# A change to a kernel

A Trainium2 kernel in Tile. Each change is traced through the code before it is run; then its result is given, and at the end why.

## The inputs

From the reference program:

~~~python
D_MODEL = 1024
BATCH = 1
SEQ = 512
DEPTH = 1
HEAD_DIM = 64
D_MIX = D_MODEL
A_HEADS = D_MIX // 2 // HEAD_DIM
A_KV = A_HEADS // 4
B_HEADS = D_MIX // 2 // HEAD_DIM
B_KV = B_HEADS // 4
D_A = A_HEADS * HEAD_DIM
D_B = B_HEADS * HEAD_DIM
KV_A = A_KV * HEAD_DIM
KV_B = B_KV * HEAD_DIM
N_HEADS_TOTAL = A_HEADS + B_HEADS
SWA_WINDOW = 128
ATTN_BLOCK = 128
CMP_LEN = 32
CMP_STRIDE = 16
CMP_HIDDEN = 256
SEL_LEN = 64
SEL_TOPK = 16
NSA_WINDOW = 512
NSA_Q_CHUNK = 32
N_NSA_BRANCHES = 3
N_BUCKETS = 32
MAX_DISTANCE = 128
FORCE_BONUS = 1e4
EPS = 1e-6
PROJ_SIZES = (D_A, KV_A, KV_A, D_A,
              D_B, KV_B, KV_B, KV_B, KV_B, KV_B, KV_B, D_B, B_HEADS * N_NSA_BRANCHES)
D_PROJ = sum(PROJ_SIZES)
DEPTH_2 = 2
GRID_W = 64
CTX_LEN = 256
N_MIXERS = 4
NORM_EPS = 1e-6
ROPE_THETA = 10000.0
BLOCK = 128
NEG_INF = -1e30
DIFF_HEADS = D_MODEL // (2 * HEAD_DIM)
DIFF_V_DIM = 2 * HEAD_DIM
DIFF_QK_WIDTH = 2 * DIFF_HEADS * HEAD_DIM
DIFF_V_WIDTH = DIFF_HEADS * DIFF_V_DIM
def setup_inputs(seed=0):
    out = dict(first_inputs(seed))
    for name, value in second_inputs(seed + 1).items():
        if name != "x":
            out[name + "_2"] = value
    return out
def setup_inputs(seed=0):
    import zlib
    import numpy as np
    out = dict(_drawn_inputs(seed))
    spreads = {}
    factors = {'b_ada': 8.0,
     'norm_gain': 5.069,
     'b_nsa_gate': 8.0,
     'q_gain_a': 8.0,
     'k_gain_a': 8.0,
     'sinks': 30.008,
     'q_gain_b': 8.0,
     'k_gain_cmp': 8.0,
     'k_gain_sel': 8.0,
     'k_gain_win': 8.0,
     'cmp_pos_k': 8.0,
     'w_cmp_k1': 4.762,
     'w_cmp_k2': 4.931,
     'rel_bias': 3.548,
     'diff_q_norm_2': 8.0,
     'diff_k_norm_2': 8.0,
     'diff_lam_q1_2': 64.0,
     'diff_lam_k1_2': 64.0,
     'diff_lam_q2_2': 8.0,
     'diff_lam_k2_2': 8.0,
     'diff_subln_2': 30.443,
     'norm2_2': 8.0}
    for name, (base, spread) in spreads.items():
        noise = np.random.default_rng([zlib.crc32(name.encode()), seed]).standard_normal(out[name].shape)
        drawn = base * np.exp(spread * noise) if base else spread * noise
        out[name] = jnp.asarray(drawn.astype(out[name].dtype))
    for name, factor in factors.items():
        out[name] = (out[name] * factor).astype(out[name].dtype)
    return out
~~~

## The kernel

This version passes the check below. Parts that the changes do not touch are left out, as marked.

~~~python
import math
from contextlib import ExitStack
import numpy as np
import concourse.bass as bass
import concourse.tile as tile
import concourse.bacc as bacc
from concourse import mybir
from concourse.bass_utils import run_bass_kernel_spmd
from concourse.masks import make_identity
F32 = mybir.dt.float32
F32R = mybir.dt.float32r
AF = mybir.ActivationFunctionType
OP = mybir.AluOpType
PSUM = bass.MemoryType.PSUM
T = 512
TC = 256
D = 1024
KT = D // 128
# ... lines 19 to 21 left out
LAM0 = 0.8 - 0.6 * math.exp(0.0)
FFT = 22
NRAW = 3
def _tiles(w):
    k, n = w.shape
    return np.ascontiguousarray(
        w.reshape(k // 128, 128, n // 128, 128).transpose(2, 1, 0, 3).reshape(n // 128, 128, k))
def _ftiles(w):
    return np.ascontiguousarray(w.T.reshape(w.shape[1] // 128, 128, w.shape[0]))
def _chunks(w, n):
    k, m = w.shape
    return np.ascontiguousarray(w.reshape(8 // n, n, 128, m).transpose(0, 2, 1, 3).reshape(8 // n, 128, n * m))
def _cols(v):
    return v.reshape(-1, 128).T
def _pair_heads(w, axis):
    w = np.moveaxis(w, axis, 0)
    s = w.shape
    w = w.reshape((2, 4, 64) + s[1:]).swapaxes(0, 1).reshape(s)
    return np.moveaxis(w, 0, axis)
VEC = [
# ... lines 42 to 50 stand in the diff
    VOFF[_n] = (_o, _w)
    _o += _w
VW = _o + (_o & 1)
def _bucket(n):
    n = np.maximum(n, 0)
    nf = np.maximum(n, 1).astype(np.float32)
    large = 16 + (np.log(nf / np.float32(16)) / np.float32(math.log(8.0)) * np.float32(16)).astype(np.int32)
# ... lines 58 to 70 stand in the diff
    mask[:8, (u < 0) | (u >= 128)] = NEG
    mask[8:, u < 0] = NEG
    rows = (np.arange(T) // 64).astype(np.float32)
    cols = (np.arange(T) % 64).astype(np.float32)
    inv = (np.float32(10000.0) ** (-np.arange(16, dtype=np.float32) / np.float32(16))).astype(np.float32)
    ar = rows[None, :] * inv[:, None]
    ac = cols[None, :] * inv[:, None]
    ang = np.concatenate([ar, ar, ac, ac], 0)
# ... lines 79 to 86 stand in the diff
    g = {k: f(v) for k, v in i.items()}
    a = {}
    a["xT"] = np.ascontiguousarray(g["x"][0].T.reshape(KT, 128, T).transpose(1, 0, 2).reshape(128, KT * T))
    a["cxT"] = np.ascontiguousarray(g["ctx_2"][0].T.reshape(KT, 128, TC).transpose(1, 0, 2).reshape(128, KT * TC))
    a["c1"] = g["c"].reshape(D)
    a["c2"] = g["c_2"].reshape(D)
    a["cc"] = g["c_ctx_2"].reshape(D)
    a["wada"] = _ftiles(g["w_ada"][0])
    a["wada2"] = np.concatenate([_ftiles(g["ada_w_2"][0]), _ftiles(g["ada_w_2"][1])], 0)
    w = g["w_in"][0]
    pts = np.cumsum([512, 128, 128, 512, 512, 128, 128, 128, 128, 128, 128, 512, 24])[:-1]
    qa, ka, va, za, qb, kc, vc, ks, vs, kw, vw, zb, gb = np.split(w, pts, axis=1)
    ph = lambda m: _pair_heads(m, 1)
    a["win"] = _tiles(np.concatenate([kc, vc, ph(za), ph(zb)], 1))
    a["wqv"] = np.concatenate([ph(qa), va, vs, vw, gb], 1).reshape(8, 128, 920)
    a["wk"] = _chunks(np.concatenate([ka, ks, kw], 1), 2)
    a["wqb"] = np.concatenate([_chunks(ph(qb)[:, :256], 4), _chunks(ph(qb)[:, 256:], 4)], 0)
    wo = g["w_out"][0]
    a["wout"] = _tiles(np.concatenate([_pair_heads(wo[:512], 0), _pair_heads(wo[512:], 0)], 0))
    for n, src in (("w1k", "w_cmp_k1"), ("w1v", "w_cmp_v1")):
        m = g[src][0].reshape(4, 4, 128, 256)
        a[n] = np.ascontiguousarray(m.transpose(0, 2, 1, 3).reshape(4, 128, 1024))
    k2 = g["w_cmp_k2"][0].reshape(2, 128, 64)
    v2 = g["w_cmp_v2"][0].reshape(2, 128, 64)
    a["w2"] = np.ascontiguousarray(
# ... lines 112 to 120 stand in the diff
        m = g["ffn_w_gate_up_2"][l]
        t = _tiles(m).reshape(2, FFT, 128, 1024)
        gu.append(t.transpose(1, 0, 2, 3).reshape(2 * FFT, 128, 1024))
        d = g["ffn_w_down_2"][l]
        d = np.concatenate([d, np.zeros((24 * 128 - d.shape[0], D), d.dtype)], 0)
        dn.append(np.concatenate([_tiles(d[s * 1024:(s + 1) * 1024]) for s in range(3)], 0))
    a["gu"] = np.ascontiguousarray(np.concatenate(gu, 0))
    a["dn"] = np.ascontiguousarray(np.concatenate(dn, 0))
    a["scin"] = _tiles(g["sc_w_in_2"][0])
    a["scout"] = _tiles(g["sc_w_out_2"][0])
    two = lambda v: np.concatenate([v, v])[:, None]
    swap = lambda v: v.reshape(2, 2, 16)[:, ::-1].reshape(64)
    row = lambda v: np.broadcast_to(v.reshape(1, -1), (128, v.size))
    pos = lambda v: v.reshape(16, 128).T
    v = {
        "norm_gain": _cols(g["norm_gain"][0]), "b_ada": _cols(g["b_ada"][0]),
        "ada_b_2": _cols(g["ada_b_2"].reshape(-1)), "norm1_2": _cols(g["norm1_2"].reshape(-1)),
        "norm2_2": _cols(g["norm2_2"].reshape(-1)),
        "gqa": two(g["q_gain_a"][0]), "gka": two(g["k_gain_a"][0]), "gqb": two(g["q_gain_b"][0]),
# ... lines 140 to 152 stand in the diff
    a["vec"] = vec
    a.update(_consts())
    return {k: np.ascontiguousarray(x) for k, x in a.items()}
class Prog:
    def __init__(self, tc, aps, out, dbg=None):
        self.tc, self.nc, self.a, self.out, self.dbg = tc, tc.nc, aps, out, dbg or {}
    def v(self, name, j=0, n=None):
        o, w = VOFF[name]
        return self.vec[:, o + j:o + j + (w if n is None else n)]
    def load(self, dst, src):
        self.nc.sync.dma_start(dst, src)
    def dump(self, name, ap):
        if name in self.dbg:
            self.nc.sync.dma_start(self.dbg[name], ap)
# ... lines 167 to 177 stand in the diff
        nc = self.nc
        whi, wlo = self.weight(src, n)
        self.background(self.rate)
        res = []
        for x in xs:
            ps = self.pm.tile([128, 512], F32, name="m")
            res.append(ps)
        for x, ps in zip(xs, res):
            o = ps[:, :x[0][0].shape[-1]]
            for k in range(kt):
                st = whi[:, k * 128:(k + 1) * 128]
                nc.tensor.matmul(o, st, x[k][0], start=k == 0, stop=False)
                nc.tensor.matmul(o, st, x[k][1], start=False, stop=False)
# ... lines 191 to 201 stand in the diff
    def spread(self, r, w, heads):
        nc = self.nc
        b = self.pt.tile([128, 512], F32, name="t")
        for tt in range(w // 128):
            n = 128 // heads
            for h in range(heads):
                st = r[:, heads * tt + h:heads * tt + h + 1].to_broadcast([128, n])
                nc.tensor.matmul(b[n * h:n * h + n, tt * 128:(tt + 1) * 128], st, self.ident, start=True, stop=True)
        return b[:, :w]
    def temps(self, es, t, raw):
        self.tmp = es.enter_context(self.tc.tile_pool(name="tmp", bufs=t))
        self.nraw = raw
    def t(self):
        return self.tmp.tile([128, 512], F32, name="t", tag="t")
    def sq(self):
        return self.tmp.tile([128, 512], F32, name="sq", tag="sq", bufs=2)
    def raw(self):
        return self.tmp.tile([128, 512], F32, name="raw", tag="raw", bufs=self.nraw)
    def mod_jobs(self, wname, t0, n, cb, bias, out, alloc=None):
        def job(j):
            raw = alloc() if alloc else self.wp.tile([128, 1024], F32, name="wraw", tag="wraw", bufs=NRAW)
            self.load(raw, self.a[wname][t0 + j])
            self.nc.vector.tensor_tensor_reduce(raw, raw, cb, 1.0, bias[:, j:j + 1], OP.mult, OP.add,
                                                out[:, j:j + 1])
        return [lambda j=j: job(j) for j in range(n)]
    def background(self, n=1):
        for _ in range(min(n, len(self.bg))):
            self.bg.pop(0)()
    def norm(self, xs, A, sh, w=T):
        nc = self.nc
        ss = self.pt.tile([128, 512], F32, name="t")
        acc = self.raw()
        for k, x in enumerate(xs):
            sq = acc if k == 0 else self.sq()
            nc.scalar.activation(sq[:, :w], x, AF.Square)
            if 0 < k < KT - 1:
                nc.gpsimd.tensor_tensor(acc[:, :w], acc[:, :w], sq[:, :w], OP.add)
        n = w // 128
        for tt in range(n):
            c = slice(tt * 128, (tt + 1) * 128)
            nc.tensor.matmul(ss[:, tt:tt + 1], acc[:, c], self.ones, start=True, stop=False)
            nc.tensor.matmul(ss[:, tt:tt + 1], sq[:, c], self.ones, start=False, stop=True)
        r = self.spread(self.rsqrt(ss[:, :n], float(D), "rn"), w, 1)
        res = []
        for k, x in enumerate(xs):
            t = self.t()
            nc.vector.scalar_tensor_tensor(t[:, :w], x, A[:, k:k + 1], r, OP.mult, OP.mult)
            if w == T:
                hi = self.hn.tile([128, 512], F32R, name="hn")
                lo = self.hn.tile([128, 512], F32R, name="hn")
            else:
                hi = self.hc.tile([128, 256], F32R, name="hc")
                lo = self.hc.tile([128, 256], F32R, name="hc")
            nc.scalar.activation(hi, t[:, :w], AF.Identity, bias=sh[:, k:k + 1])
# ... lines 256 to 269 stand in the diff
        nc, tc = self.nc, self.tc
        with ExitStack() as es:
            pool = lambda n, b, **k: es.enter_context(tc.tile_pool(name=n, bufs=b, **k))
            self.cst = pool("cst", 1)
            self.wp = pool("wp", 2)
            self.hn = pool("hn", 16)
            self.hp = pool("hp", 8)
            self.stat = pool("stat", 4)
            self.dram = pool("dram", 1, space=bass.MemoryType.DRAM)
            self.setup()
            with ExitStack() as e2:
                self.block1(e2)
            with ExitStack() as e2:
                self.diff(e2)
            with ExitStack() as e2:
                self.ffn(e2, 0)
            with ExitStack() as e2:
                self.sconv(e2)
            with ExitStack() as e2:
                self.ffn(e2, 1)
    def psum(self, es, **bufs):
        for n, b in bufs.items():
            setattr(self, "p" + n, es.enter_context(self.tc.tile_pool(name="ps_" + n, bufs=b, space=PSUM)))
    def setup(self):
        nc, c = self.nc, self.cst
        self.vec = c.tile([128, VW], F32, name="vec")
        self.bc = lambda n: bass.AP(tensor=self.a[n].tensor, offset=self.a[n].offset, ap=[[0, 128], [1, D]])
        self.load(self.vec, self.a["vec"])
        self.cb2 = c.tile([128, D], F32, name="cb2")
        self.ones = c.tile([128, 1], F32, name="ones")
# ... lines 300 to 308 stand in the diff
        self.mod1 = c.tile([128, 24], F32, name="mod1")
        self.mod2 = [c.tile([128, 48], F32, name=f"mod2{l}") for l in range(2)]
        self.modc = c.tile([128, 16], F32, name="modc")
    def load_x(self):
        self.h = []
        for k in range(KT):
            t = self.hp.tile([128, T], F32, name="h", tag="h")
            self.load(t, self.a["xT"][:, k * T:(k + 1) * T])
            self.h.append(t)
    def gain(self, name, g, sc, n=8):
        t = self.cst.tile([128, 8], F32, name=name)
        self.nc.vector.scalar_tensor_tensor(t, sc, 1.0, g, OP.add, OP.mult)
        return t
    def block1(self, es):
        nc, tc, a = self.nc, self.tc, self.a
        pool = lambda n, b, **k: es.enter_context(tc.tile_pool(name=n, bufs=b, **k))
        self.psum(es, m=2, t=2, o=1, s=3)
        self.temps(es, 4, 2)
        cbp = pool("cb", 2)
        B = pool("b1", 1)
        qp = pool("qp", 8)
        kp = pool("kp", 1)
        vp = pool("vp", 1)
# ... lines 332 to 335 left out
        st = pool("st", 4)
        wide = lambda: pp.tile([128, 1280], F32, name="p")
        self.rate = 0
        ba = self.v("b_ada")
        b2 = self.v("ada_b_2")
        cb1 = cbp.tile([128, D], F32, name="cb1", tag="c")
        self.load(cb1, self.bc("c1"))
        nc.scalar.activation(cb1, cb1, AF.Silu)
        self.load_x()
        rb = B.tile([32, 16], F32, name="rb")
        self.load(rb, a["relb"])
        hot = self.wp.tile([128, 1024], F32, name="hot", tag="wraw", bufs=NRAW)
# ... lines 348 to 357 left out
            t = tp.tile([128, 512], F32, name="tt")
# ... lines 359 to 362 left out
        gk = B.tile([128, 4], F32, name="gk")
# ... lines 364 to 367 left out
        vt = []
# ... lines 369 to 375 left out
        ss = self.pt.tile([128, 512], F32, name="t")
        for k in range(KT):
            sq = self.sq()
# ... lines 379 to 387 left out
        scale, shift = ada(8), ada(0)
        qacc = [self.ps.tile([128, 512], F32, name="s") for i in range(3)] + [self.po.tile([128, 512], F32, name="o")]
        vacc = [(self.pm if i < 2 else self.pt).tile([128, 512], F32, name="m" if i < 2 else "t") for i in range(4)]
        hs = []
        for k in range(KT):
            scale[k]()
            shift[k]()
            wh, wl = self.weight(a["wqv"][k], 920)
# ... lines 396 to 406 left out
            for t in range(4):
                xh, xl = hi[:, t * 128:(t + 1) * 128], lo[:, t * 128:(t + 1) * 128]
# ... lines 409 to 423 left out
        self.rate = 2
        win = lambda j: self.lin(a["win"][j], [hs])[0]
        def head_norm(ps, w):
            n = self.t()[:, :w]
            nc.scalar.activation(n, ps, AF.Copy)
            sq = self.sq()[:, :w]
            nc.scalar.activation(sq, n, AF.Square)
            h = w // 64
            ss = st.tile([128, 8], F32, name="hss")[:, :h]
# ... lines 433 to 461 left out
        def values():
            acc = vacc
            for t in range(4):
                for b in range(3):
                    src = acc[t][:, b * 128:(b + 1) * 128].rearrange("p (g d) -> p g d", g=2)
                    dst = lambda x: x[:, t, :].rearrange("p (g d) -> p g d", g=3)[:, 0::2, :]
# ... lines 468 to 474 left out
        def gather(n, j, pos):
            ps = win(j)
            raw = self.raw()
# ... lines 478 to 488 left out
        def mlp1(n):
            x = XR[n]
            ps = self.pm.tile([128, 512], F32, name="m")
            for c in range(4):
                raw = self.wp.tile([128, 1024], F32, name="wraw", tag="wraw", bufs=NRAW)
# ... lines 494 to 502 left out
            pt = self.pt.tile([128, 512], F32, name="t")
# ... lines 504 to 511 left out
        def mlp2():
# ... lines 513 to 517 left out
            sq = self.sq()
# ... lines 519 to 521 left out
            ss = self.pt.tile([128, 512], F32, name="t")
            nc.tensor.matmul(ss[:62, :1], sq[:64, :62], self.ones[:64], start=True, stop=True)
            rk = self.rsqrt(ss[:62, :1], 64.0, "rc")
# ... lines 525 to 529 left out
            for g in range(2):
                r = slice(64 * g, 64 * g + 64)
                c = slice(32 * g, 32 * g + 31)
                src = kc[r, 31 * g:31 * g + 31]
# ... lines 534 to 549 left out
        qa, qb, kk, ot, z, ys = {}, {}, {}, {}, {}, {}
        def weights(q, kt, g, h, br):
            win_only = br == 0
            rows = slice(64 * g, 64 * g + 64)
            tt = table(h + (0 if win_only else 8), 256 if win_only else 512)
            P = []
            pw = wide()
            pc = 0
            nm = st.tile([128, 4], F32, name="nm")
            sm = st.tile([128, 4], F32, name="sm")
            for i in range(4):
                k0 = max(0, i - 1) * 128 if win_only else 0
                n = (i + 1) * 128 - k0
                o = self.ps.tile([128, 512], F32, name="s")[:, :n]
                qs = slice(i * 128, (i + 1) * 128)
                ks = slice(k0, k0 + n)
                nc.tensor.matmul(o, q[g][:, qs], kt[g][:, ks], start=True, stop=False)
                nc.tensor.matmul(o, q[g][rows, qs], kt[2][rows, ks], start=False, stop=True)
                p = pw[:, pc:pc + n]
                pc += n
                init = nsink[:, h:h + 1] if win_only else 1e30
                nc.vector.tensor_tensor_reduce(p, o, tt[:, :n][:, ::-1], -1.0, init,
                                               OP.add, OP.min, nm[:, i:i + 1])
                nc.scalar.activation(p, p, AF.Exp, bias=nm[:, i:i + 1], scale=-1.0, accum_out=sm[:, i:i + 1])
                P.append((p, n, k0 // 128))
            r = st.tile([128, 4], F32, name="rr")
            if win_only:
                es_ = st.tile([128, 4], F32, name="es")
                nc.scalar.activation(es_, nm, AF.Exp, bias=self.v("sinks", h, 1))
                nc.vector.tensor_tensor(sm, sm, es_, OP.add)
                nc.vector.reciprocal(r, sm)
            else:
                nc.vector.reciprocal(r, sm)
                nc.vector.tensor_tensor(r, r, gt[:, :, h * 3 + br], OP.mult)
            for i in range(4):
                p, n, _ = P[i]
                nc.scalar.activation(p, p, AF.Copy, scale=r[:, i:i + 1])
            return P
        def outputs(o, P, g, br):
            for gr in ([(0, 1), (2, 3)] if br == 0 else [(0,), (1,), (2, 3)]):
                ps = self.pt.tile([128, 512], F32, name="t")
                c = 0
                part = []
# ... lines 593 to 608 left out
        def cweights(j):
# ... lines 610 to 614 left out
            for g in range(2):
                ps = self.ps.tile([128, 512], F32, name="s")
                r = slice(64 * g, 64 * g + 64)
                for i in range(4):
                    qs = slice(i * 128, (i + 1) * 128)
# ... lines 620 to 637 left out
        def coutputs(o, s3):
            hi = ptp.tile([128, 512], F32R, name="pth")[:64]
            lo = ptp.tile([128, 512], F32R, name="ptl")[:64]
            pt = self.pt.tile([128, 512], F32, name="t")
# ... lines 642 to 658 left out
        def keep(x, o):
# ... lines 660 to 670 left out
        cur = {}
# ... lines 672 to 699 left out
        for c in range(4):
            wh, wl = self.weight(a["wk"][c], 768)
            self.background(self.rate)
            for x in range(2):
# ... lines 704 to 706 left out
                for t in range(4):
                    tk = slice(t * 128, (t + 1) * 128)
# ... lines 709 to 721 left out
        def qb_proj(b):
            acc = [self.pm.tile([128, 512], F32, name="m") for i in range(2)]
            for c in range(2):
                wh, wl = self.weight(a["wqb"][2 * b + c])
                self.background(self.rate)
                for x in range(4):
# ... lines 728 to 730 left out
                    for t in range(4):
                        tk = slice(t * 128, (t + 1) * 128)
# ... lines 733 to 743 left out
        q0, q1 = lambda: qb_proj(0), lambda: qb_proj(1)
        units = [
            (a_unit(0, 0), [lambda: setk(1), m1k]), (a_unit(0, 1), [lambda: setk(2), m1v]), (a_unit(1, 0), [q0]),
# ... lines 747 to 749 left out
            (b_unit(0, 1, 2), [q1]),
# ... lines 751 to 758 left out
        for (first, second), jobs in units:
# ... lines 760 to 763 left out
            for f in jobs:
# ... lines 765 to 768 left out
        self.hs1 = self.dram.tile([128, KT * T], F32, name="hs1")
        ys = [ys[x] for x in range(8)]
        for k in range(8):
            ps = self.lin(a["wout"][k], [ys])[0]
            self.resid(ps, self.mod1[:, 16 + k:17 + k], k)
            self.load(self.hs1[:, k * T:(k + 1) * T], self.h[k])
        for k in range(8):
            self.dump(f"h1_{k}", self.h[k])
        self.background(99)
    def diff(self, es):
# ... lines 779 to 785 stand in the diff
        self.bg += self.mod_jobs("wada2", 16, 32, self.cb2, self.v("ada_b_2")[:, 16:48], m[:, 16:48])
# ... lines 787 to 814 stand in the diff
            self.load(t, a["cxT"][:, i * 512:(i + 1) * 512])
# ... lines 816 to 892 stand in the diff
                e = ep.tile([128, 768], F32, name="e")
                for c in range(2):
# ... lines 895 to 906 stand in the diff
            for k2 in range(3):
                ps = self.pt.tile([128, 512], F32, name="t")
                for x in range(4):
                    kt = 2 * k2 + x // 2
                    nc.tensor.transpose(ps[:, x * 128:(x + 1) * 128], at[x % 2][:, kt * 128:(kt + 1) * 128],
                                        self.ident)
                hi = ptp.tile([128, 512], F32R, name="pth")
                lo = ptp.tile([128, 512], F32R, name="ptl")
                self.split(ps, hi, lo)
                for x in range(2):
                    kt = 2 * k2 + x
                    vh = V[p, kt][:, g * 128:(g + 1) * 128]
                    vl = V[p, kt][:, 256 + g * 128:256 + (g + 1) * 128]
                    c = slice(x * 256, (x + 1) * 256)
# ... lines 921 to 927 stand in the diff
            nc.scalar.activation(sq, orw, AF.Square)
# ... lines 929 to 947 stand in the diff
                if i == 1:
                    cur["o"] = self.po.tile([128, 512], F32, name="o")
# ... lines 950 to 984 stand in the diff
            self.load(old, self.hs1[:, kx * T:(kx + 1) * T])
            ps = self.lin(a["dwo"][kx], [[ats[x] for x in range(8)]])[0]
            t = self.hp.tile([128, T], F32, name="h", tag="h")
            nc.vector.scalar_tensor_tensor(t, ps, m[:, 16 + kx:17 + kx], old, OP.mult, OP.add)
            self.h[kx] = t
        for kx in range(8):
            self.dump(f"h2_{kx}", self.h[kx])
    def ffn(self, es, l):
        nc, tc, a = self.nc, self.tc, self.a
        pool = lambda n, b, **k: es.enter_context(tc.tile_pool(name=n, bufs=b, **k))
        m = self.mod2[l]
        self.psum(es, m=6, t=2)
        self.temps(es, 6, 2)
# ... lines 998 to 1000 left out
        A = self.gain(f"Af{l}", self.v("norm2_2")[:, 8 * l:8 * l + 8], m[:, 32:40])
        hs = self.norm(self.h, A, m[:, 24:32])
        actp = pool(f"act{l}", 32)
        sg = pool(f"sg{l}", 2)
        for s in range(3):
            n = min(8, FFT - 8 * s)
            act = []
            for j in range(n):
                t = 8 * s + j
                g = self.lin(a["gu"][44 * l + 2 * t], [hs])[0]
                u = self.lin(a["gu"][44 * l + 2 * t + 1], [hs])[0]
# ... lines 1012 to 1016 left out
                self.split(sl, hi, lo)
                act.append((hi, lo))
            for k in range(8):
                ps = self.lin(a["dn"][24 * l + 8 * s + k], [act], n, 128 * n)[0]
# ... lines 1021 to 1026 left out
    def sconv(self, es):
# ... lines 1028 to 1030 left out
        self.psum(es, m=6, t=2)
        self.temps(es, 6, 2)
        A = self.gain("As", self.v("norm1_2")[:, 8:16], m[:, 8:16])
        hs = self.norm(self.h, A, m[:, 0:8])
# ... lines 1035 to 1075 left out
~~~

## The check

Each version is built for the chip and then run in the instruction-level simulator with its race detector on. The run must end, and the outputs must be finite and agree with the reference within bounds. A version can fail by a data race, a semaphore race, a deadlock, NaN or inf, wrong values, a read of memory that it has not written, or a refusal by the build. The simulator fills memory that was never written with NaN and refuses most reads of bytes that still belong to an earlier tile. Tile gives a tile its slot at its first write; tiles of one tag take their slots in the order in which the code first writes them, while other ready work may be reordered; a deadlock over slots is found when the kernel is built.

## Change 1, to the kernel above

~~~diff
--- before.py
+++ after.py
@@ -42,9 +42,9 @@
     ("norm_gain", 8), ("b_ada", 24), ("ada_b_2", 96), ("norm1_2", 16), ("norm2_2", 16),
     ("gqa", 1), ("gka", 1), ("gqb", 1), ("gkc", 1), ("gks", 1), ("gkw", 1),
     ("sinks", 8), ("bgate", 24), ("posk", 16), ("posv", 16),
-    ("gdq", 1), ("gdk", 1), ("gdqs", 1), ("gdks", 1), ("subln", 1), ("conv", 24),
-    ("lq1", 64), ("lk1", 64), ("lq2", 64), ("lk2", 64),
+    ("gdk", 1), ("subln", 1), ("conv", 24),
 ]
+ROWS = ["gdq", "gdqs", "gdkr", "gdkrs", "lq1", "lk1", "lq2", "lk2"]
 VOFF = {}
 _o = 0
 for _n, _w in VEC:
@@ -58,13 +58,9 @@
     return np.where(n < 16, n, np.minimum(large, 31))
 def _consts():
     p = np.arange(128)
-    sel = np.zeros((128, 2), np.float32)
-    sel[:64, 0] = 1.0
-    sel[64:, 1] = 1.0
     t = np.arange(4)[None, :, None] * 128 + p[:, None, None]
     n = np.arange(32)[None, None, :]
     cmask = np.where((n < 31) & (16 * n + 31 <= t), 0.0, NEG).astype(np.float32).reshape(128, 128)
-    c128 = np.concatenate([sel, cmask], 1)
     u = np.arange(UW) - 127
     hot = (np.arange(32)[:, None] == _bucket(u)[None, :]).astype(np.float32)
     mask = np.zeros((16, UW), np.float32)
@@ -79,8 +75,9 @@
     sgn = np.where((np.arange(64) // 16) % 2 == 0, -1.0, 1.0).astype(np.float32)
     cos = np.cos(ang).astype(np.float32)
     sin = (np.sin(ang).astype(np.float32) * sgn[:, None]).astype(np.float32)
-    rope = np.concatenate([np.tile(cos, (2, 1)), np.tile(sin, (2, 1))], 1)
-    return {"c128": c128, "hot": hot, "bmask": mask,
+    tok = lambda m: m.T.reshape(4, 128, 64).transpose(1, 0, 2).reshape(128, 256)
+    rope = np.concatenate([tok(cos), tok(sin)], 1)
+    return {"cmask": cmask, "hot": hot, "bmask": mask,
             "rope": np.ascontiguousarray(rope)}
 def prep(i):
     f = lambda a: np.asarray(a)
@@ -112,9 +109,9 @@
         np.concatenate([k2, k2, v2], 2).transpose(1, 0, 2).reshape(128, 384))
     a["relb"] = g["rel_bias"]
     qkv = g["diff_w_qkv_2"][0]
-    a["dqk"] = _tiles(qkv[:, :2048])
-    wvd = qkv[:, 2048:].reshape(2, 4, 128, 4, 256)
-    a["dv"] = np.ascontiguousarray(wvd.transpose(3, 0, 2, 1, 4).reshape(8, 128, 1024))
+    part = qkv.reshape(D, 3, 2, 4, 128)
+    pair = lambda kind, p: part[:, kind, :, p].reshape(D, 256) if kind < 2 else qkv[:, 2048 + 256 * p:2304 + 256 * p]
+    a["dqkv"] = np.concatenate([_chunks(pair(kind, p), 4) for kind in range(3) for p in range(4)], 0)
     a["dwo"] = _tiles(g["diff_w_o_2"][0])
     gu, dn = [], []
     for l in range(2):
@@ -140,13 +137,17 @@
         "gkc": two(g["k_gain_cmp"][0]), "gks": two(g["k_gain_sel"][0]), "gkw": two(g["k_gain_win"][0]),
         "sinks": row(g["sinks"][0]), "bgate": row(g["b_nsa_gate"][0]),
         "posk": pos(g["cmp_pos_k"][0]), "posv": pos(g["cmp_pos_v"][0]),
-        "gdqs": two(swap(g["diff_q_norm_2"][0])), "gdks": two(swap(g["diff_k_norm_2"][0])),
-        "gdq": two(g["diff_q_norm_2"][0]), "gdk": two(g["diff_k_norm_2"][0]),
+        "gdk": two(g["diff_k_norm_2"][0]),
         "subln": g["diff_subln_2"][0][:, None],
         "conv": np.concatenate([_cols(g["sc_conv_w_2"][0][k]) for k in range(3)], 1),
+    }
+    rows = {
+        "gdq": row(g["diff_q_norm_2"][0]), "gdqs": row(swap(g["diff_q_norm_2"][0])),
+        "gdkr": row(g["diff_k_norm_2"][0]), "gdkrs": row(swap(g["diff_k_norm_2"][0])),
         "lq1": row(g["diff_lam_q1_2"][0]), "lk1": row(g["diff_lam_k1_2"][0]),
         "lq2": row(g["diff_lam_q2_2"][0]), "lk2": row(g["diff_lam_k2_2"][0]),
     }
+    a["rows"] = np.concatenate([rows[n] for n in ROWS], 1)
     vec = np.zeros((128, VW), np.float32)
     for n, (o, wd) in VOFF.items():
         vec[:, o:o + wd] = v[n]
@@ -167,11 +168,11 @@
     def split(self, src, hi, lo, eng=None):
         self.nc.scalar.activation(hi, src, AF.Copy)
         (eng or self.nc.vector).tensor_sub(lo, src, hi.bitcast(F32))
-    def weight(self, src, n=1024):
+    def weight(self, src, n=1024, pool=None):
         raw = self.wp.tile([128, 1024], F32, name="wraw", tag="wraw", bufs=NRAW)
         self.load(raw[:, :n], src[:, :n])
-        hi = self.wp.tile([128, 1024], F32R, name="whi")
-        lo = self.wp.tile([128, 1024], F32R, name="wlo")
+        hi = (pool or self.wp).tile([128, 1024], F32R, name="whi")
+        lo = (pool or self.wp).tile([128, 1024], F32R, name="wlo")
         self.split(raw[:, :n], hi[:, :n], lo[:, :n])
         return hi, lo
     def lin(self, src, xs, kt=8, n=1024, outs=None):
@@ -191,11 +192,12 @@
             for k in range(kt):
                 nc.tensor.matmul(o, wlo[:, k * 128:(k + 1) * 128], x[k][0], start=False, stop=k == kt - 1)
         return res
-    def rsqrt(self, ss, n, name):
+    def rsqrt(self, ss, n, name, r=None):
         nc = self.nc
         p, w = ss.shape
         v = self.stat.tile([128, 64], F32, name="rv", bufs=2)[:p, :w]
-        r = self.stat.tile([128, max(w, 16)], F32, name=name)[:p, :w]
+        if r is None:
+            r = self.stat.tile([128, max(w, 16)], F32, name=name)[:p, :w]
         nc.vector.tensor_scalar(v, ss, 1.0 / n, EPS, OP.mult, OP.add)
         nc.gpsimd.tensor_tensor(r, v, self.half[:p, :w], OP.pow)
         return r
@@ -256,14 +258,6 @@
             nc.vector.scalar_tensor_tensor(lo, t[:, :w], sh[:, k:k + 1], hi.bitcast(F32), OP.add, OP.subtract)
             res.append((hi, lo))
         return res
-    def head_stat(self, src, ss, c):
-        nc = self.nc
-        w = src.shape[-1]
-        sq = self.sq()
-        nc.scalar.activation(sq[:, :w], src, AF.Square)
-        for tt in range(w // 128):
-            nc.tensor.matmul(ss[:, c + 2 * tt:c + 2 * tt + 2], sq[:, tt * 128:(tt + 1) * 128], self.sel,
-                             start=True, stop=True)
     def resid(self, ps, gcol, k):
         self.nc.vector.scalar_tensor_tensor(self.h[k], ps, gcol, self.h[k], OP.mult, OP.add)
     def go(self):
@@ -300,9 +294,8 @@
         nc.vector.memset(self.ones, 1.0)
         self.half = c.tile([128, 64], F32, name="half")
         nc.vector.memset(self.half, -0.5)
-        c128 = c.tile([128, 130], F32, name="c128")
-        self.load(c128, self.a["c128"])
-        self.sel, self.cmask = c128[:, :2], c128[:, 2:130]
+        self.cmask = c.tile([128, 128], F32, name="cmask")
+        self.load(self.cmask, self.a["cmask"])
         self.ident = c.tile([128, 128], F32, name="ident")
         make_identity(nc, self.ident)
         self.bg, self.rate = [], 1
@@ -779,7 +772,7 @@
         nc, tc, a = self.nc, self.tc, self.a
         pool = lambda n, b, **k: es.enter_context(tc.tile_pool(name=n, bufs=b, **k))
         self.psum(es, m=2, t=2, o=1, s=3)
-        self.temps(es, 4, 2)
+        self.temps(es, 5, 2)
         B = pool("d1", 1)
         self.hc = pool("hc", 16)
         m, mc = self.mod2[0], self.modc
@@ -787,28 +780,37 @@
         self.rate = 1
         A = self.gain("A2", self.v("norm1_2")[:, 0:8], m[:, 8:16])
         Ac = self.gain("A2c", self.v("norm1_2")[:, 0:8], mc[:, 8:16])
-        qp = pool("dq", 6)
+        wx = pool("wx", 1)
+        qp = pool("dq", 4)
         kp = pool("dk", 8)
-        vp = pool("dv", 9)
+        vp = pool("dv", 8)
         ep = pool("de", 5)
         ptp = pool("dpt", 2)
+        up = pool("du", 2)
         st = pool("dst", 4)
-        rope_t = B.tile([128, 2 * T], F32, name="rope")
-        self.load(rope_t, a["rope"])
-        cos, sin = rope_t[:, :T], rope_t[:, T:]
-        gq = B.tile([128, 2], F32, name="dgq")
-        nc.vector.tensor_scalar(gq[:, 0:1], self.v("gdq"), 0.125, None, OP.mult)
-        nc.vector.tensor_scalar(gq[:, 1:2], self.v("gdqs"), 0.125, None, OP.mult)
+        rt, rows = self.t(), self.t()
+        self.load(rt, a["rope"])
+        self.load(rows, a["rows"])
+        row = lambda n: rows[:, 64 * ROWS.index(n):64 * ROWS.index(n) + 64]
+        tabs = []
+        for n, c in (("gdq", 0.125), ("gdkr", 1.0)):
+            for x, sw in ((0, ""), (1, "s")):
+                d = B.tile([128, 4, 64], F32, name=f"rt{n}{x}")
+                nc.vector.scalar_tensor_tensor(d, rt[:, 256 * x:256 * x + 256].rearrange("p (t d) -> p t d", d=64), c,
+                                               row(n + sw)[:, None, :].to_broadcast([128, 4, 64]),
+                                               OP.mult, OP.mult)
+                tabs.append(d)
+        gk = self.v("gdk")
         gs = B.tile([128, 1], F32, name="dgs")
         nc.vector.tensor_scalar(gs, self.v("subln"), 1.0 - LAM0, None, OP.mult)
         l4 = B.tile([128, 4], F32, name="l4")
         lj = B.tile([128, 64], F32, name="lj")
-        nc.vector.tensor_tensor_reduce(lj, self.v("lq1"), self.v("lk1"), 1.0, 0.0, OP.mult, OP.add, l4[:, 0:1])
-        nc.vector.tensor_tensor_reduce(lj, self.v("lq2"), self.v("lk2"), 1.0, 0.0, OP.mult, OP.add, l4[:, 1:2])
+        nc.vector.tensor_tensor_reduce(lj, row("lq1"), row("lk1"), 1.0, 0.0, OP.mult, OP.add, l4[:, 0:1])
+        nc.vector.tensor_tensor_reduce(lj, row("lq2"), row("lk2"), 1.0, 0.0, OP.mult, OP.add, l4[:, 1:2])
         nc.scalar.activation(l4[:, 0:2], l4[:, 0:2], AF.Exp)
-        nc.vector.tensor_tensor(l4[:, 2:3], l4[:, 0:1], l4[:, 1:2], OP.subtract)
-        lam = l4[:, 3:4]
-        nc.vector.tensor_scalar(lam, l4[:, 2:3], LAM0, None, OP.add)
+        nc.vector.tensor_tensor(l4[:, 2:3], l4[:, 1:2], l4[:, 0:1], OP.subtract)
+        nlam = l4[:, 3:4]
+        nc.vector.tensor_scalar(nlam, l4[:, 2:3], -LAM0, None, OP.add)
         cx = []
         for i in range(4):
             t = ptp.tile([128, 512], F32, name="pth" if i < 2 else "ptl")
@@ -816,77 +818,120 @@
             cx += [t[:, :TC], t[:, TC:]]
         hcx = self.norm(cx, Ac, mc[:, 0:8], TC)
         hs = self.norm(self.h, A, m[:, 0:8])
-        def rope(src, g, gs_):
-            u, s = self.t(), self.t()
-            nc.vector.scalar_tensor_tensor(u, src, g, cos, OP.mult, OP.mult)
-            nc.vector.stream_shuffle(s, src, [i ^ 16 for i in range(32)])
-            nc.vector.scalar_tensor_tensor(s, s, gs_, sin, OP.mult, OP.mult)
-            nc.gpsimd.tensor_tensor(u, u, s, OP.add)
-            return u
-        Q, K, V, RQ, ats = {}, {}, {}, {}, {}
-        def proj_q(p, mm):
-            ps = self.lin(a["dqk"][4 * mm + p], [hs])[0]
-            ss = self.pt.tile([128, 512], F32, name="t")
-            self.head_stat(ps, ss, 0)
-            RQ[p, mm] = self.rsqrt(ss[:, :8], 64.0, "rq")
-            n = rope(ps, gq[:, 0:1], gq[:, 1:2])
-            if mm == 0 and p in (1, 3):
-                hi = self.hp.tile([128, 512], F32R, name="h", tag="h")
-                lo = self.hp.tile([128, 512], F32R, name="h", tag="h")
-            else:
-                hi = qp.tile([128, 512], F32R, name="q")
-                lo = qp.tile([128, 512], F32R, name="q")
-            self.split(n, hi, lo)
-            Q[p, mm] = (hi, lo)
-        def proj_k(p, mm):
-            ps, pc = self.lin(a["dqk"][8 + 4 * mm + p], [hs, hcx])
-            ss = self.pt.tile([128, 512], F32, name="t")
-            self.head_stat(ps, ss, 0)
-            n = rope(ps, self.v("gdk"), self.v("gdks"))
-            rawc = self.raw()
-            nc.scalar.activation(rawc[:, :TC], pc[:, :TC], AF.Copy)
-            self.head_stat(rawc[:, :TC], ss, 8)
-            rt = self.rsqrt(ss[:, :12], 64.0, "rk")
-            hi = kp.tile([128, 768], F32R, name="k")
-            lo = kp.tile([128, 768], F32R, name="k")
-            nc.vector.tensor_tensor(n, n, self.spread(rt[:, :8], T, 2), OP.mult)
-            self.split(n, hi[:, :T], lo[:, :T])
-            nc.vector.scalar_tensor_tensor(rawc[:, :TC], rawc[:, :TC], self.v("gdk"),
-                                           self.spread(rt[:, 8:12], TC, 2), OP.mult, OP.mult)
-            self.split(rawc[:, :TC], hi[:, T:], lo[:, T:])
-            K[p, mm] = (hi, lo)
-        W = {}
-        def proj_v(p, t):
-            if t == 0:
-                W[p] = [self.weight(a["dv"][2 * p + c]) for c in range(2)]
-            w = W[p]
-            ps = self.pm.tile([128, 512], F32, name="m")
+        keep = self.dram.tile([128, 6 * T], F32, name="keep")
+        W, N, Q, K, V, RQ, ats = {}, {}, {}, {}, {}, {}, {}
+        def tokens(kind, p, t):
+            if (kind, p) not in W:
+                W[kind, p] = [self.weight(a["dqkv"][8 * kind + 2 * p + c], 1024, wx if c else None)
+                              for c in range(2)]
+                self.background(self.rate)
+                self.background(self.rate)
+            w = W[kind, p]
+            ps = self.pm.tile([128, 512], F32, name="m")[:, :256]
             src, t0 = (hs, t) if t < 4 else (hcx, t - 4)
             for kk in range(8):
                 c, x = divmod(kk, 4)
                 wh, wl = (w[c][i][:, x * 256:(x + 1) * 256] for i in range(2))
                 xh, xl = (src[kk][i][:, t0 * 128:(t0 + 1) * 128] for i in range(2))
-                nc.tensor.matmul(ps[:, :256], xh, wh, start=kk == 0, stop=False)
-                nc.tensor.matmul(ps[:, :256], xh, wl, start=False, stop=False)
-                nc.tensor.matmul(ps[:, :256], xl, wh, start=False, stop=kk == 7)
+                nc.tensor.matmul(ps, xh, wh, start=kk == 0, stop=False)
+                nc.tensor.matmul(ps, xh, wl, start=False, stop=False)
+                nc.tensor.matmul(ps, xl, wh, start=False, stop=kk == 7)
+            return ps
+        def stat(ps, ss):
+            sq = self.sq()[:, :256]
+            nc.scalar.activation(sq, ps, AF.Square)
+            nc.vector.tensor_reduce(ss, sq.rearrange("p (h d) -> p h d", d=64), mybir.AxisListType.X, OP.add)
+        def rope(ps, t, cos, sin, out):
+            u = up.tile([128, 256], F32, name="u")
+            v = up.tile([128, 256], F32, name="v")
+            heads = lambda x: x.rearrange("p (h d) -> p h d", d=64)
+            part = lambda x: x.rearrange("p (h a b c) -> p h a b c", a=2, b=2, c=16)
+            nc.vector.tensor_tensor(heads(u), heads(ps), cos[:, t][:, None, :].to_broadcast([128, 4, 64]), OP.mult)
+            sn = sin[:, t].rearrange("p (a b c) -> p a b c", a=2, b=2)
+            for b in range(2):
+                nc.vector.tensor_tensor(part(v)[:, :, :, b], part(ps)[:, :, :, 1 - b],
+                                        sn[:, :, b][:, None].to_broadcast([128, 4, 2, 16]), OP.mult)
+            nc.gpsimd.tensor_tensor(out, u, v, OP.add)
+        def piece(kind, p, t):
+            return N[kind, p][t // 2][:, t % 2 * 256:t % 2 * 256 + 256]
+        def proj_q(p, t):
+            if t % 2 == 0:
+                N.setdefault((0, p), []).append(self.t())
+            if t == 0:
+                RQ[p] = (st.tile([128, 16], F32, name="qss", bufs=2), st.tile([128, 16], F32, name="rq", bufs=2))
+            ps = tokens(0, p, t)
+            stat(ps, RQ[p][0][:, 4 * t:4 * t + 4])
+            rope(ps, t, tabs[0], tabs[1], piece(0, p, t))
+            if t == 3:
+                self.rsqrt(RQ[p][0], 64.0, None, RQ[p][1])
+        def turn_q(p, mm):
+            ps = self.pt.tile([128, 512], F32, name="t")
+            for t in range(4):
+                nc.tensor.transpose(ps[:, t * 128:(t + 1) * 128], piece(0, p, t)[:, mm * 128:mm * 128 + 128], self.ident)
+            al = [qp if p % 2 and (mm or x == 2) else self.hp for x in range(3)]
+            q0, q1, ql = (q.tile([128, 512], F32R, name="h" if q is self.hp else "q", tag="h" if q is self.hp else "q")
+                          for q in al)
+            for r, dst in ((slice(0, 64), q0), (slice(64, 128), q1)):
+                nc.scalar.activation(dst[0:64], ps[r], AF.Copy)
+                nc.scalar.activation(dst[64:128], ps[r], AF.Copy)
+                nc.vector.tensor_sub(ql[r], ps[r], dst[r].bitcast(F32))
+            Q[p, mm] = (q0, q1, ql)
+        def proj_k(p, t):
+            if (1, p) not in N:
+                N[1, p] = [None] * 3
+            if N[1, p][t // 2] is None:
+                N[1, p][t // 2] = self.t()
+            n = piece(1, p, t)
+            ps = tokens(1, p, t)
+            ss = st.tile([128, 4], F32, name="kss")
+            stat(ps, ss)
+            r = self.rsqrt(ss, 64.0, "rk")
+            rb = r[:, :, None].to_broadcast([128, 4, 64])
+            heads = lambda x: x.rearrange("p (h d) -> p h d", d=64)
+            if t < 4:
+                rope(ps, t, tabs[2], tabs[3], n)
+                nc.vector.tensor_tensor(heads(n), heads(n), rb, OP.mult)
+            else:
+                nc.vector.tensor_tensor(heads(n), heads(ps), rb, OP.mult)
+        def turn_k(p, mm):
+            ps = self.pt.tile([128, 512], F32, name="t")
+            for t in range(4):
+                nc.tensor.transpose(ps[:, t * 128:(t + 1) * 128], piece(1, p, t)[:, mm * 128:mm * 128 + 128], self.ident)
+            x = kp.tile([128, 768], F32R, name="k")
+            y = kp.tile([128, 768], F32R, name="k")
+            u, v = slice(0, 64), slice(64, 128)
+            nc.scalar.activation(x[u, :T], ps[u], AF.Copy)
+            nc.scalar.activation(y[v, :T], ps[v], AF.Copy)
+            nc.vector.tensor_sub(x[v, :T], ps[u], x[u, :T].bitcast(F32))
+            nc.vector.tensor_sub(y[u, :T], ps[v], y[v, :T].bitcast(F32))
+            ps = self.pt.tile([128, 512], F32, name="t")[:, :TC]
+            for t in range(2):
+                nc.tensor.transpose(ps[:, t * 128:(t + 1) * 128], piece(1, p, 4 + t)[:, mm * 128:mm * 128 + 128],
+                                    self.ident)
+            nc.scalar.activation(x[u, T:], ps[u], AF.Copy, scale=gk[u])
+            nc.scalar.activation(y[v, T:], ps[v], AF.Copy, scale=gk[v])
+            nc.vector.scalar_tensor_tensor(x[v, T:], ps[u], gk[u], x[u, T:].bitcast(F32), OP.mult, OP.subtract)
+            nc.vector.scalar_tensor_tensor(y[u, T:], ps[v], gk[v], y[v, T:].bitcast(F32), OP.mult, OP.subtract)
+            K[p, mm] = (x, y)
+        def proj_v(p, t):
+            ps = tokens(2, p, t)
             vt = vp.tile([128, 512], F32R, name="v")
-            self.split(ps[:, :256], vt[:, :256], vt[:, 256:])
+            self.split(ps, vt[:, :256], vt[:, 256:])
             V[p, t] = vt
-        def weights(p, g, i):
+        def weights(p, g, i, r0):
             rows = slice(64 * g, 64 * g + 64)
             qs = slice(i * 128, (i + 1) * 128)
             e2, sm = [], st.tile([128, 4], F32, name="sm")
             for mm in range(2):
-                q, k = Q[p, mm], K[p, mm]
+                q, k = Q[p, mm], K[p, mm][g]
                 nm = st.tile([128, 4], F32, name="nm")
-                rr = RQ[p, mm][:, 2 * i + g:2 * i + g + 1]
+                rr = RQ[p][1][:, 4 * i + 2 * mm + g:4 * i + 2 * mm + g + 1]
                 sp = []
                 for c in range(2):
                     s = self.ps.tile([128, 512], F32, name="s")[:, :384]
                     ks = slice(c * 384, (c + 1) * 384)
-                    nc.tensor.matmul(s, q[0][rows, qs], k[0][rows, ks], start=True, stop=False)
-                    nc.tensor.matmul(s, q[0][rows, qs], k[1][rows, ks], start=False, stop=False)
-                    nc.tensor.matmul(s, q[1][rows, qs], k[0][rows, ks], start=False, stop=True)
+                    nc.tensor.matmul(s, q[g][:, qs], k[:, ks], start=True, stop=False)
+                    nc.tensor.matmul(s, q[2][rows, qs], k[rows, ks], start=False, stop=True)
                     nc.vector.tensor_reduce(nm[:, c:c + 1], s, mybir.AxisListType.X, OP.max, negate=True)
                     sp.append(s)
                 nc.vector.scalar_tensor_tensor(nm[:, 2:3], nm[:, 0:1], nm[:, 1:2], rr, OP.min, OP.mult)
@@ -895,12 +940,12 @@
                     nc.scalar.activation(e[:, c * 384:(c + 1) * 384], sp[c], AF.Exp, bias=nm[:, 2:3],
                                          scale=rr, accum_out=sm[:, 2 * c + mm:2 * c + mm + 1])
                 e2.append(e)
-            r = st.tile([128, 2], F32, name="rr")
-            nc.vector.tensor_tensor(r, sm[:, 0:2], sm[:, 2:4], OP.add)
-            nc.vector.reciprocal(r, r)
-            nc.vector.tensor_tensor(r[:, 1:2], r[:, 1:2], lam, OP.mult)
-            nc.vector.tensor_scalar(e2[1], e2[1], r[:, 1:2], None, OP.mult)
-            nc.vector.scalar_tensor_tensor(e2[0], e2[0], r[:, 0:1], e2[1], OP.mult, OP.subtract)
+            d = st.tile([128, 4], F32, name="rr")
+            nc.vector.tensor_tensor(d[:, 0:2], sm[:, 0:2], sm[:, 2:4], OP.add)
+            nc.vector.reciprocal(d[:, 2:3], d[:, 1:2])
+            nc.vector.reciprocal(r0, d[:, 0:1])
+            nc.vector.scalar_tensor_tensor(d[:, 3:4], d[:, 0:1], d[:, 2:3], nlam, OP.mult, OP.mult)
+            nc.vector.scalar_tensor_tensor(e2[0], e2[1], d[:, 3:4], e2[0], OP.mult, OP.add)
             return e2[0]
         def outputs(o, at, p, g, hf):
             oh = o[:, hf * 256:(hf + 1) * 256]
@@ -921,7 +966,7 @@
                     nc.tensor.matmul(oh, vh, hi[:, c], start=kt == 0, stop=False)
                     nc.tensor.matmul(oh, vh, lo[:, c], start=False, stop=False)
                     nc.tensor.matmul(oh, vl, hi[:, c], start=False, stop=kt == 5)
-        def subln(o, x):
+        def subln(o, x, r0):
             orw = self.raw()
             nc.scalar.activation(orw, o, AF.Copy)
             sq = self.sq()
@@ -929,19 +974,30 @@
             ss = self.pt.tile([128, 512], F32, name="t")
             for tt in range(4):
                 nc.tensor.matmul(ss[:, tt:tt + 1], sq[:, tt * 128:(tt + 1) * 128], self.ones, start=True, stop=True)
-            r = self.spread(self.rsqrt(ss[:, :4], 128.0, "ro"), T, 1)
-            n = self.hp.tile([128, 512], F32, name="h", tag="h") if x < 6 else self.t()
-            nc.vector.scalar_tensor_tensor(n, orw, gs, r, OP.mult, OP.mult)
-            ats[x] = n
-        def split_o(x):
+            s2 = st.tile([128, 4], F32, name="s2")
+            nc.vector.tensor_tensor(s2, ss[:, :4], r0, OP.mult)
+            nc.vector.tensor_tensor(s2, s2, r0, OP.mult)
+            r = self.rsqrt(s2, 128.0, "ro")
+            nc.vector.tensor_tensor(r, r, r0, OP.mult)
+            nc.vector.scalar_tensor_tensor(orw, orw, gs, self.spread(r, T, 1), OP.mult, OP.mult)
+            if x < 6:
+                self.load(keep[:, x * T:(x + 1) * T], orw)
+            else:
+                split_o(x, orw)
+        def split_o(x, src=None):
+            if src is None:
+                src = self.hp.tile([128, 512], F32, name="h", tag="h")
+                self.load(src, keep[:, x * T:(x + 1) * T])
             hi = self.hn.tile([128, 512], F32R, name="hn")
             lo = self.hn.tile([128, 512], F32R, name="hn")
-            self.split(ats[x], hi, lo)
+            self.split(src, hi, lo)
             ats[x] = (hi, lo)
         cur = {}
         def unit(p, g, i):
             def first():
-                cur[i % 2] = weights(p, g, i)
+                if i == 0:
+                    cur["r0", g] = st.tile([128, 4], F32, name="r0", bufs=2)
+                cur[i % 2] = weights(p, g, i, cur["r0", g][:, i:i + 1])
                 if i % 2:
                     cur["at", i // 2] = (cur[0], cur[1])
             def second():
@@ -950,35 +1006,41 @@
                 if i % 2:
                     outputs(cur["o"], cur["at", i // 2], p, g, i // 2)
                 if i == 3:
-                    subln(cur["o"], 2 * p + g)
-                    if p == 3:
-                        for x in range(6 if g == 0 else 0):
-                            split_o(x)
-                        split_o(6 + g)
+                    subln(cur["o"], 2 * p + g, cur["r0", g])
             return first, second
         def jobs(p):
-            f = [lambda mm=mm: proj_q(p, mm) for mm in range(2)] + [lambda mm=mm: proj_k(p, mm) for mm in range(2)]
-            return f + [lambda t=t: proj_v(p, t) for t in range(6)]
-        todo = jobs(0)
-        for f in todo[:7]:
+            f = [(2.6, lambda t=t: proj_q(p, t)) for t in range(4)]
+            k = [(2.6, lambda t=t: proj_k(p, t)) for t in (4, 5, 0, 1, 2, 3)]
+            v = [(2.6, lambda t=t: proj_v(p, t)) for t in (4, 5, 0, 1, 2, 3)]
+            tq = [(0.4, lambda mm=mm: turn_q(p, mm)) for mm in range(2)]
+            tk = [(0.7, lambda mm=mm: turn_k(p, mm)) for mm in range(2)]
+            if p == 0:
+                return k + f + tk + v[:2] + tq, v[2:]
+            return f + k[:1] + tq + k[1:] + v[:1] + tk + v[1:2], v[2:]
+        todo, after = jobs(0)
+        for _, f in todo:
             f()
-        todo = todo[7:]
         late = None
         for p in range(4):
-            todo += jobs(p + 1)[:7] if p < 3 else []
-            after = jobs(p + 1)[7:] if p < 3 else []
-            n = len(todo)
-            done = 0
+            own = after
+            todo, after = jobs(p + 1) if p < 3 else ([], [])
+            todo = own + todo
+            total = sum(c for c, _ in todo)
+            done = 0.0
             for u in range(8):
                 first, second = unit(p, u // 4, u % 4)
                 first()
                 if late:
                     late()
                 late = second
-                while done < n and (done * 8 < n * (u + 1) or (u == 1 and done < 3)):
-                    todo.pop(0)()
-                    done += 1
-            todo = after
+                while todo and (done < total * (u + 1) / 8 - 1.0 or (u == 1 and any(x in todo for x in own))):
+                    c, f = todo.pop(0)
+                    f()
+                    done += c
+                if p == 3 and 0 < u < 7:
+                    split_o(u - 1)
+            for _, f in todo:
+                f()
         late()
         for kx in range(8):
             old = self.raw()
~~~

### Trace

1. Hunks in order.
 - VEC, ROWS: drops gdq, gdqs, gdks and the four 64-wide lambdas from `vec`; adds DRAM `rows` [128, 512].
 - `_consts`: `sel` goes, `cmask` stands alone; rope becomes token-major [128, 512].
 - `prep`: `dqk`/`dv` become `dqkv`, 24 chunks of [128, 1024].
 - `weight` takes a pool; `rsqrt` takes a destination; `head_stat` is removed; setup loads `cmask`.
 - `diff`: tag t 4→5, `wx` 1, dq 6→4, dv 9→8, `du` 2, DRAM `keep`; new `tokens`, `stat`, `rope`, `turn_q`, `turn_k`.
 - `weights`, `subln`, `split_o` and the unit loop: 1/d0 deferred, results parked in `keep`, new schedule.

2. Layouts. `part = qkv.reshape(D, 3, 2, 4, 128)`; `part[:, kind, :, p]` is [D, 2, 128], so its 256 columns are (mm, g, d). The old tile index was `4 * mm + p`, which agrees. `_chunks(.., 4)` gives two chunks per (kind, p) with rows c*512 + x*128, and `divmod(kk, 4)` reads them so. The index `8 * kind + 2 * p + c` covers 0..23. The statistic column `4 * i + 2 * mm + g` matches the four heads that `stat` reduces.

3. Rope. `tok` gives [128, 4, 64] for cos and sin. `part(v)[:, :, :, b]` takes `part(ps)[:, :, :, 1 - b]` times sin times the swapped gain, which is the gain of the source position. The 0.125 is in both q tables. The operands have at most three free dims, [4, 2, 16], one input in PSUM and one in SBUF; the GpSimd add sees only SBUF tiles u, v and t.

4. Do `rt` and `rows` lose their slots before use? Both are tag t; the tables and both lambda reductions stand before `self.norm(cx, ...)`, so all reads precede the reuse. `rows` is 8*64 = 512 wide and fills the tile exactly.

5. Tag t later. For p=0, k takes 3 tiles and q 2: five. For p=1, `f` takes 2 and `k[:1]` 1 after `tk`/`tq` of p=0 have read the old five. `k[1:]` takes 2 more, again five. `subln` no longer takes one. It closes.

6. Weights. `wx` has one slot for whi and one for wlo. Order for p=0: six k, four q, then v(4), v(5); the last four v are `own` and run before `f` of p=1. Each (kind, p) ends before the next begins, except that v pauses, and no new weight is asked for in the pause. So a single slot never waits on a later user.

7. Turned q. Even p takes 6 tiles from `hp`; odd p takes 2 from `hp` and 4 from `qp`. With two p alive: 8 of 8 and 4 of 4. The old `self.h` tiles were last read by `self.norm(self.h, ...)`; the residual returns through `hs1`. `dk`: 4 per p, two p alive, 8.

8. Is dv=8 too few? During p, 6 tiles of p and 2 of p+1 live. The remaining four of p+1 are emitted after `late()` at u=0, which emits the last outputs of p. Outputs first run for i=1, in `late()` at u=2, and the u==1 condition has drained `own` by then.

9. Scores. q0 holds head 0's high part in both halves; x holds high in 0:64 and low in 64:128. The 128-row product gives qhi*khi + qhi*klo; `q[2][rows]` with `k[rows]` gives qlo*khi. For g=1, y[v] is high and y[u] low, so rows 64:128 pair correctly. `tensor_sub(x[v, :T], ps[u], x[u, :T]...)` has one PSUM and one SBUF input, both starting at partition 0, so the hang of two SBUF inputs in different quadrants, as the Trainium skill gives it for VectorE, does not arise. The context part has `gk[u]` and `x[u, T:]` on one quadrant too.

10. Softmax. d3 = d0 * (1/d1) * nlam with nlam = l1 - l0 - LAM0; e0 + d3*e1 times 1/d0 is the old result. `subln` forms ss*r0*r0, the rsqrt, then times r0: the mean square of the scaled row with EPS intact. All four columns of r0 are written before i=3's `second`. r0 has 2 slots: the next g's tile is allocated one unit before the old one's last read, and the third needs the first, already read.

11. Tail. x<6 goes to `keep`; x=5 is stored in `late()` at p=3, u=0, and read at u=6. `split_o(0)` runs at u=1 after `own` is drained, so the 16 `hn` slots of hs are released; 8 pairs refill them. `hp` then has six free slots for `src`. The later `h` tiles follow the last q reads.

12. Background jobs: 12 weights times 2 plus 8 `lin` calls in dwo give 32, the length of the list. m[:, 16:24] is written by the first 8, well before the gate reads it.

13. PSUM: 2+2+1+3 = 8 banks, unchanged. `turn_k` takes two t tiles in turn; the Tile-generated waits separate the ACT and DVE reads.

14. SBUF in bytes.
 - cst: vec 1024 + cb2 4096 + ones 32 + half 256 + cmask 512 + ident 512 + mods 544 + six gains 192 = 7168.
 - wp 28672, hn 32768, hp 16384: running 84992.
 - stat: rv 512 and rn, rc, rk, ro at 256 each = 1536: 86528.
 - tmp 18432: 104960. d1: 4096+32+32+256: 109376.
 - hc 16384, wx 8192, dq 8192, dk 24576: 166720.
 - dv 16384, de 15360, dpt 8192, du 4096: 210752.
 - dst 960: 211712.

 The Trainium skill puts usable space near 208 KiB, about 212,800, leaving about 1,100. Each unseen stat name costs 256; four fit. The left-out block1 lines decide how many exist, and also whether anything there still uses `self.sel`. From the printed lines it fits narrowly.

15. Weighing. No printed line gives a wrong index, an unwritten read or a slot cycle. The tightest place is SBUF space, then the single `wx` slot, closed by `todo = own + todo`. The riskiest new access is the `keep` round trip, closed by Tile's tracking of the DRAM tile and by `split_o(u - 1)` coming after the store. The forecast is a pass, with a build refusal for space as the main alternative.

Verdict before the run: it passes the check (chance of passing: 77 in 100).

### Result

The version passed the check.

## Why change 1 passed

A near version deadlocked:

~~~text
DeadlockException: Deadlock detected!
Tile whi_4323 (needed by I-4325, InstActivation from kernel.py::169) is waiting for a slot of tag 'whi' (without tag= or offset=, a tile's tag is its name) of pool 'wx' (bufs=1); all of that tag's slots are held by whi_4237.
Tile whi_4556 (needed by I-4558, InstActivation from kernel.py::169) is waiting for a slot of tag 'whi' (without tag= or offset=, a tile's tag is its name) of pool 'wp' (bufs=2); all of that tag's slots are held by whi_4231, whi_4317.
[cut]
~~~

From that version to this one:

~~~diff
--- before.py
+++ after.py
@@ -1016,5 +1016,5 @@
             tk = [(0.7, lambda mm=mm: turn_k(p, mm)) for mm in range(2)]
             if p == 0:
-                return k[:2] + v[:2] + k[2:] + f + tk + tq, v[2:]
+                return k + f + tk + v[:2] + tq, v[2:]
             return f + k[:1] + tq + k[1:] + v[:1] + tk + v[1:2], v[2:]
         todo, after = jobs(0)
~~~

The riskiest place is the weight storage. `wx = pool("wx", 1)` gives one slot each to `whi` and `wlo` of every second chunk, and the pair that `tokens` puts in `W` is read until the last `proj_*` of that kind and `p` has run. By the code, this holds if one kind's `tokens` calls finish before another kind loads its weights.

The passing line is `return k + f + tk + v[:2] + tq, v[2:]`. All six K calls end, then all four Q calls, then V begins; `todo = own + todo` finishes V before the next pair's `f`.

The near version had `k[:2] + v[:2] + k[2:]`. V's second chunk asked `wx` for a slot while K's still had four calls to serve. The message says `whi_4323` waits for the slot held by `whi_4237`. Likely these are V's and K's second chunks, and `whi_4231` and `whi_4317`, which hold `wp`, are their first chunks. K's slot frees only after `k[2:]`. Those calls come after V's two in the code, and since tiles of one tag are first written in code order, their `ps` tiles need the two `pm` slots that the two V calls hold. The wait on `wp` by `whi_4556` is likely the next kind, Q, queued behind the same knot. The build found the cycle, so there was no program.

On a chip. No chip run of this version is shown, and a pass in the simulator leaves that open.

The trace in hindsight. Step 6 decided it: K, Q and V follow one another, and "no new weight is asked for in the pause". One false step: step 10's "allocated one unit before the old one's last read". `first()` of u=4 and the `late()` that reads the old `r0` stand in the same trip, so two slots still suffice. Step 15 credits `todo = own + todo`, which guards the change of pair; within p=0 the guard is the order `k + f + tk + v[:2] + tq`. Step 14's sum recounts to 211712 bytes, but its open part, unseen stat names and any left use of `self.sel`, rested on left-out lines; the pass settles both for the build.

To carry over. When weights are cached across calls in a one-slot pool, list the calls in emitted order and check that the last reader of one cached pair comes before the first write of the next.
